# A change to a kernel

A Trainium2 kernel in Tile for eight cores. Each change is traced through the code before it is run; then its result is given, and at the end why.

## The inputs

From the reference program:

~~~python
D_MODEL = 1024
BATCH = 1
SEQ = 512
DEPTH = 2
M_HEADS = 4
M_DH = D_MODEL // M_HEADS
M_W = M_HEADS * M_DH
M_CHUNK = 128
CONV_W = 4
POOL_WINDOWS = (2, 4, 8, 16)
POOL_GROUPS = 4
POOL_W = D_MODEL
POOL_G = POOL_W // POOL_GROUPS
A_HEADS = 8
A_DK = 64
A_DV = 2 * A_DK
A_QK_W = A_HEADS * 2 * A_DK
A_V_W = A_HEADS * A_DV
Q_BLOCK = 128
ROPE_THETA = 10000.0
N_BRANCH = 3
FF = -(-8 * D_MODEL // (3 * 256)) * 256
NORM_EPS = 1e-6
NEG_BIG = -1e30
SPLIT_SIZES = (M_W, M_W, M_W, M_W, M_HEADS, M_HEADS, POOL_W, A_QK_W, A_QK_W, A_V_W, N_BRANCH * D_MODEL)
N_IN = sum(SPLIT_SIZES)
kernel_name = "hybrid_mlstm_pool_diffattn_block"
_drawn_inputs = setup_float32
def setup_float32(seed: int = 0) -> dict:
    key = jax.random.key(0)
    ks = jax.random.split(key, 18)
    f32 = jnp.float32
    def nrm(k, shape, scale):
        return jax.random.normal(k, shape, f32) * scale
    x = nrm(ks[0], (BATCH, SEQ, D_MODEL), 1.0)
    g_mix = 1.0 + nrm(ks[1], (DEPTH, D_MODEL), 0.02)
    w_in = nrm(ks[2], (DEPTH, D_MODEL, N_IN), D_MODEL ** -0.5)
    b_i = nrm(ks[3], (DEPTH, M_HEADS), 0.1)
    b_f = jnp.linspace(3.0, 6.0, M_HEADS, dtype=f32)[None, :] + nrm(ks[4], (DEPTH, M_HEADS), 0.1)
    b_if = jnp.concatenate([b_i, b_f], axis=-1)
    conv_qk = nrm(ks[5], (DEPTH, CONV_W, 2 * M_W), CONV_W ** -0.5)
    w_m_out = nrm(ks[6], (DEPTH, M_W, D_MODEL), M_W ** -0.5)
    w_pool = nrm(ks[7], (DEPTH, POOL_GROUPS, POOL_G, POOL_G), POOL_G ** -0.5)
    pool_scale = 1.0 + nrm(ks[8], (DEPTH, POOL_W), 0.02)
    g_qk = 1.0 + nrm(ks[9], (DEPTH, 2, A_DK), 0.02)
    lam_p = nrm(ks[10], (DEPTH, 4, A_DK), 0.1)
    g_diff_head = 1.0 + nrm(ks[11], (DEPTH, A_DV), 0.02)
    w_diff_out = nrm(ks[12], (DEPTH, A_V_W, D_MODEL), A_V_W ** -0.5)
    w_out = nrm(ks[13], (DEPTH, D_MODEL, D_MODEL), D_MODEL ** -0.5)
    g_ffn = 1.0 + nrm(ks[14], (DEPTH, D_MODEL), 0.02)
    w_gate_up = nrm(ks[15], (DEPTH, D_MODEL, 2 * FF), D_MODEL ** -0.5)
    w_down = nrm(ks[16], (DEPTH, FF, D_MODEL), FF ** -0.5)
    return {"x": x, "g_mix": g_mix, "w_in": w_in, "b_if": b_if, "conv_qk": conv_qk,
            "w_m_out": w_m_out, "w_pool": w_pool, "pool_scale": pool_scale, "g_qk": g_qk,
            "lam_p": lam_p, "g_diff_head": g_diff_head, "w_diff_out": w_diff_out, "w_out": w_out,
            "g_ffn": g_ffn, "w_gate_up": w_gate_up, "w_down": w_down}
def setup_float32(seed=0):
    import zlib
    import numpy as np
    out = dict(_drawn_inputs(seed))
    spreads = {}
    factors = {'pool_scale': 4.774, 'g_qk': 3.693, 'g_diff_head': 5.014, 'g_ffn': 3.064}
    for name, (base, spread) in spreads.items():
        noise = np.random.default_rng([zlib.crc32(name.encode()), seed]).standard_normal(out[name].shape)
        drawn = base * np.exp(spread * noise) if base else spread * noise
        out[name] = __import__('jax').numpy.asarray(drawn.astype(out[name].dtype))
    for name, factor in factors.items():
        out[name] = (out[name] * factor).astype(out[name].dtype)
    return out
def setup_inputs():
    return {k: jnp.asarray(v).astype(jnp.bfloat16) for k, v in setup_float32(0).items()}
~~~

## The kernel

This version passes the check below.

~~~python
import contextlib
import math
import numpy as np
import ml_dtypes
from concourse import mybir, bass
BF = mybir.dt.bfloat16
HF = mybir.dt.float16
F32 = mybir.dt.float32
ALU = mybir.AluOpType
ACTF = mybir.ActivationFunctionType
AX = mybir.AxisListType
D = 1024
S = 512
DEPTH = 2
FF = 2816
FC = FF // 8
EPS = 1e-6
NEG = -1e30
O_MQ, O_MK, O_MV, O_MO, O_IF, O_PU, O_AQ, O_AK, O_AV, O_G = (
    0, 1024, 2048, 3072, 4096, 4104, 5128, 6152, 7176, 8200)
FT = (128, 128, 96)
NH = 2
_z = (np.cos(np.pi * (np.arange(64) + 0.5) / 64) + 1) / 2
LG = [float(c) for c in np.polynomial.polynomial.polyfit(_z, np.log1p(_z), 3)]
HS = S // NH
NB = HS // 128
LEAD = (0.0, 0.0)
def input_shard_spec():
    all8 = ("core_a", "core_b", "hbm")
    return {
        "w_m_out": (None, None, all8),
        "w_diff_out": (None, None, all8),
        "w_out": (None, None, all8),
        "w_down": (None, None, all8),
        "w_pool": (None, ("core_a", "core_b"), None, "hbm"),
        "g_ffn": (None, all8),
        "pool_scale": (None, all8),
    }
def _consts():
    p = np.arange(128)
    ident = np.eye(128, dtype=np.float32)
    mask = np.where(p[None, :] > p[:, None], NEG, 0.0).astype(np.float32)
    perm = np.zeros((128, 128), np.float32)
    partner = (p // 64) * 64 + (p % 64 + 32) % 64
    perm[partner, p] = 1.0
    bones = (p[:, None] // 64 == p[None, :] // 64).astype(np.float32) / 64.0
    bf = np.concatenate([ident, mask, perm, bones, np.ones((128, 128), np.float32)], 1)
    half = 32
    inv = 10000.0 ** (-np.arange(half, dtype=np.float32) / half)
    ang = np.arange(S, dtype=np.float32)[None, :] * inv.astype(np.float32)[p % 32][:, None]
    cos = np.cos(ang)
    sin = np.sin(ang) * np.where(p % 64 < 32, -1.0, 1.0)[:, None]
    tri = (p[:, None] <= p[None, :]).astype(np.float32)
    ones = np.ones((128, 128), np.float32)
    pmask = np.where(p[:, None] > p[None, :], 1e30, 0.0)
    f32 = np.concatenate([ident, tri, ones, pmask], 1).astype(np.float32)
    cs = np.concatenate([cos, sin], 1).astype(np.float16)
    band = np.zeros((4, 128, 272), np.float32)
    for g, w in enumerate((2, 4, 8, 16)):
        inw = (p[:, None] <= p[None, :]) & (p[:, None] > p[None, :] - w)
        cnt = np.minimum(p + 1, w).astype(np.float32)
        band[g, :, 0:128] = inw / cnt[None, :] - ident
        band[g, :, 128:256] = inw / float(w) - ident
        t = np.arange(16)
        band[g, :, 256:272] = (p[:, None] > t[None, :] + 128 - w) / float(w)
    return bf.astype(ml_dtypes.bfloat16), f32, cs, band.reshape(512, 272).astype(ml_dtypes.bfloat16)
class _Tile:
    def __init__(self, rec, pool, shape, dt, tag, bufs, name, psum):
        self.rec, self.pool, self.shape, self.dt, self.tag, self.bufs, self.name, self.psum = rec, pool, list(shape), dt, tag, bufs, name, psum
        self.real, self.hist, self.users = None, [], 0
        self.slot = (id(pool), tag)
        rec.cap[self.slot] = max(bufs, rec.cap.get(self.slot, 0))
    def get(self):
        if self.real is None:
            self.real = self.pool.tile(self.shape, self.dt, tag=self.tag, bufs=self.bufs, name=self.name)
        return self.real
    def __getitem__(self, idx):
        ix = idx if isinstance(idx, tuple) else (idx,)
        reg = []
        for d, n in enumerate(self.shape):
            i = ix[d] if d < len(ix) else slice(None)
            if isinstance(i, slice):
                lo, hi, _ = i.indices(n)
            elif isinstance(i, int):
                lo, hi = i, i + 1
            else:
                lo, hi = 0, n
            reg.append((lo, hi))
        return _Ap(self, (("__getitem__", (idx,), {}),), tuple(reg))
class _Ap:
    def __init__(self, base, chain, reg):
        self.base, self.chain, self.reg = base, chain, reg
    def get(self):
        v = self.base.get()
        for m, a, k in self.chain:
            v = getattr(v, m)(*a, **k)
        return v
    def __getitem__(self, idx):
        return _Ap(self.base, self.chain + (("__getitem__", (idx,), {}),), self.reg)
    def __getattr__(self, m):
        if m.startswith("_"):
            raise AttributeError(m)
        return lambda *a, **k: _Ap(self.base, self.chain + ((m, a, k),), self.reg)
    @property
    def cols(self):
        n = 1
        for lo, hi in self.reg[1:]:
            n *= hi - lo
        return n
    @property
    def bytes(self):
        return self.cols * (self.reg[0][1] - self.reg[0][0]) * (4 if self.base.dt == F32 else 2)
class _Op:
    __slots__ = ("i", "eng", "dur", "lat", "dma", "emit", "preds", "succs", "tiles", "cp", "start", "end", "left", "ready", "lead")
class _Recorder:
    HOP = 0.19
    SAME = {"pe": 0.0, "dve": 0.13, "act": 0.12, "pool": 0.12, "sp": 0.0}
    def __init__(self):
        self.ops, self.cap, self.lead = [], {}, 0.0
    def add(self, eng, dur, emit, reads, writes, lat=0.0, dma=0.0):
        o = _Op()
        o.i, o.eng, o.dur, o.lat, o.dma, o.emit = len(self.ops), eng, dur, lat, dma, emit
        o.preds, o.succs, o.tiles = {}, [], []
        o.lead = self.lead
        for aps, wr in ((reads, False), (writes, True)):
            for a in aps:
                if not isinstance(a, _Ap):
                    continue
                t = a.base
                reg = None if (t.psum and eng == "pe" and wr) else a.reg
                keep = []
                for p, preg, pwr in t.hist:
                    hit = (wr or pwr) and (reg is None or preg is None or all(x[0] < y[1] and y[0] < x[1] for x, y in zip(reg, preg)))
                    if hit and p is not o:
                        o.preds[p.i] = o.preds.get(p.i, False) or pwr
                    inside = wr and hit and p is not o and (reg is None or (preg is not None and all(
                        x[0] <= y[0] and y[1] <= x[1] for x, y in zip(reg, preg))))
                    if not inside:
                        keep.append((p, preg, pwr))
                keep.append((o, reg, wr))
                t.hist = keep
                if t not in o.tiles:
                    o.tiles.append(t)
                    t.users += 1
        self.ops.append(o)
        return o
    def schedule(self):
        import heapq
        ops = self.ops
        for o in ops:
            for p in o.preds:
                ops[p].succs.append(o.i)
        for o in reversed(ops):
            o.cp = max([0.0] + [ops[s].cp + (self.HOP if ops[s].eng != o.eng else self.SAME[o.eng]) for s in o.succs]) + o.dur + o.lat + o.dma
        engs = ["pe", "dve", "act", "pool", "sp"]
        free = {e: 0.0 for e in engs}
        dma_free = 0.0
        waiting = {e: [] for e in engs}
        for o in ops:
            o.left, o.ready = len(o.preds), 0.0
        events = [0.0]
        pend = []
        for o in ops:
            if not o.left:
                heapq.heappush(pend, (0.0, o.i))
        used = {}
        live, freeing = {}, []
        done, order, now = 0, [], 0.0
        n = len(ops)
        while len(order) < n:
            while pend and pend[0][0] <= now + 1e-9:
                _, i = heapq.heappop(pend)
                heapq.heappush(waiting[ops[i].eng], (-ops[i].cp - ops[i].lead, i))
            while freeing and freeing[0][0] <= now + 1e-9:
                _, _, slot = heapq.heappop(freeing)
                used[slot] -= 1
            moved = False
            for e in engs:
                if free[e] > now + 1e-9:
                    continue
                skipped = []
                while waiting[e]:
                    pr, i = heapq.heappop(waiting[e])
                    o = ops[i]
                    need = [t for t in o.tiles if id(t) not in live]
                    cnt = {}
                    for t in need:
                        cnt[t.slot] = cnt.get(t.slot, 0) + 1
                    if any(used.get(s, 0) + c > self.cap[s] for s, c in cnt.items()):
                        skipped.append((pr, i))
                        continue
                    for t in need:
                        live[id(t)] = t.users
                        used[t.slot] = used.get(t.slot, 0) + 1
                    o.start = now
                    free[e] = now + o.dur
                    end = now + o.dur + o.lat
                    if o.dma:
                        b = max(now + o.dur + o.lat * 0.5, dma_free)
                        dma_free = b + o.dma
                        end = dma_free + o.lat * 0.5
                    o.end = end
                    order.append(o)
                    moved = True
                    for t in o.tiles:
                        live[id(t)] -= 1
                        if live[id(t)] == 0:
                            heapq.heappush(freeing, (end + self.HOP, id(t), t.slot))
                    for s in o.succs:
                        q = ops[s]
                        hop = self.SAME[e] if q.eng == e and not o.dma else self.HOP
                        q.ready = max(q.ready, end + hop)
                        q.left -= 1
                        if not q.left:
                            heapq.heappush(pend, (q.ready, q.i))
                    break
                for x in skipped:
                    heapq.heappush(waiting[e], x)
            if moved:
                continue
            nxt = [f for f in free.values() if f > now + 1e-9]
            if pend:
                nxt.append(pend[0][0])
            if freeing:
                nxt.append(freeing[0][0])
            nxt = [x for x in nxt if x > now + 1e-9]
            assert nxt, "no instruction can start: a tag has too few buffers"
            now = min(nxt)
        self.order = sorted(order, key=lambda o: (o.start, o.i))
        return max(o.end for o in ops)
    def emit(self):
        for o in self.order:
            o.emit()
class _Pool:
    def __init__(self, rec, pool, psum=False):
        self.rec, self.pool, self.psum, self.n = rec, pool, psum, 0
    def tile(self, shape, dt, tag=None, bufs=1, name=None):
        self.n += 1
        return _Tile(self.rec, self.pool, shape, dt, tag or f"{name}_{self.n}", bufs, name, self.psum)
def _real(v):
    return v.get() if isinstance(v, _Ap) else v
class _Engine:
    def __init__(self, rec, name, eng):
        self.rec, self.name, self.eng = rec, name, eng
    def cost(self, m, out, ins_):
        n = out.cols
        if self.name == "act":
            return 0.055 + n * 0.00083
        if self.name == "pool":
            return 0.35 + 0.16 * n if m == "tensor_tensor" and n < 64 else 0.1 + n * 0.0022
        if self.name == "dve":
            if m == "reduce_max" or m == "reduce_sum":
                n = max(a.cols for a in ins_)
            if m == "tensor_tensor_scan":
                return 0.07 + n * 0.0021
            fast = not out.base.psum and not any(a.base.psum for a in ins_) and m not in ("scalar_tensor_tensor", "reduce_max", "reduce_sum")
            return 0.067 + n * (0.00055 if fast else 0.00104)
        raise ValueError(self.name)
    def __getattr__(self, m):
        def call(*args, **kw):
            vals = list(args) + list(kw.values())
            out = kw["out"] if "out" in kw else args[0]
            outs = [out] + ([kw["accum_out"]] if "accum_out" in kw else [])
            ins_ = [v for v in vals if isinstance(v, _Ap) and not any(v is o for o in outs)]
            if any(v is out for v in (list(args[1:]) + [x for k, x in kw.items() if k != "out"])):
                ins_.append(out)
            dur = self.cost(m, out, ins_) + (0.09 if "accum_out" in kw else 0.0)
            def emit():
                getattr(self.eng, m)(*[_real(a) for a in args], **{k: _real(v) for k, v in kw.items()})
            self.rec.add(self.name, dur, emit, ins_, outs)
        return call
class _Tensor:
    def __init__(self, rec, eng):
        self.rec, self.eng = rec, eng
    def transpose(self, out, in_, ident):
        f32 = in_.base.dt == F32
        self.rec.add("pe", 0.24 if f32 else 0.067, lambda: self.eng.transpose(_real(out), _real(in_), _real(ident)), [in_, ident], [out])
    def group(self, out, pairs, start=True, stop=True, unit=4):
        n = len(pairs)
        for c0 in range(0, n, unit):
            part = list(range(c0, min(n, c0 + unit)))
            f32 = pairs[c0][0].base.dt == F32
            cols = max(out.cols, 32)
            dur = len(part) * max(0.026, cols * 0.000513 * (4 if f32 else 1))
            def emit(part=part):
                for i in part:
                    self.eng.matmul(_real(out), lhsT=_real(pairs[i][0]), rhs=_real(pairs[i][1]), start=start and i == 0, stop=stop and i == n - 1)
            self.rec.add("pe", dur, emit, [a for i in part for a in pairs[i]], [out])
class _Sync:
    def __init__(self, rec, eng):
        self.rec, self.eng = rec, eng
    def dma_start(self, out, in_, slow=False):
        ap = out if isinstance(out, _Ap) else in_
        cost = max(0.02, ap.bytes / (180e3 if slow else 360e3))
        self.rec.add("sp", 0.4, lambda: self.eng.dma_start(out=_real(out), in_=_real(in_)), [in_], [out], lat=1.8, dma=cost)
class _Nc:
    def __init__(self, rec, nc):
        self.vector, self.scalar, self.gpsimd = (_Engine(rec, n, e) for n, e in (("dve", nc.vector), ("act", nc.scalar), ("pool", nc.gpsimd)))
        self.tensor, self.sync = _Tensor(rec, nc.tensor), _Sync(rec, nc.sync)
def kernel(tc, ins, outs):
    nc = tc.nc
    out = outs[0]
    cbf, cf32, ccs, cband = _consts()
    d_bf = nc.inline_tensor(cbf, name="k_cbf")
    d_f32 = nc.inline_tensor(cf32, name="k_cf32")
    d_cs = nc.inline_tensor(ccs, name="k_cs")
    d_band = nc.inline_tensor(cband, name="k_band")
    lam_init = [0.8 - 0.6 * math.exp(-0.3 * l) for l in range(DEPTH)]
    pid = nc.sync.partition_id()
    vpid = nc.vector.partition_id()
    own = bass.ds(pid * 128, 128)
    nc.scalar.preload_act_table_set("exp_and_others")
    core = nc
    with contextlib.ExitStack() as es:
        rec = _Recorder()
        cp, wp, rp, ap, ap2 = (_Pool(rec, es.enter_context(tc.sbuf_pool(name=n, bufs=1))) for n in ("const", "wts", "remote", "act", "act2"))
        pp = _Pool(rec, es.enter_context(tc.psum_pool(name="psum", bufs=1)), psum=True)
        nc = _Nc(rec, core)
        epsc = cp.tile([128, 1], F32, name="epsc")
        nc.vector.memset(epsc[:], math.log(2.0))
        mhalf = cp.tile([128, 8], F32, name="mhalf")
        nc.vector.memset(mhalf[:], -0.5)
        lab = ["st"]
        def psum(tag, shape, dt=F32):
            tag = tag[:-1]
            return pp.tile(shape, dt, tag=tag, bufs={"mm": 5, "x": 3}[tag], name="ps_" + lab[0])
        R = {}
        for h in range(NH):
            for nms in (("o", "f0"), ("hm", "f1"), ("mg", "xb"), ("xa",), ("f2",)):
                t = rp.tile([128, 8, HS], BF, name=f"r_{nms[0]}{h}")
                for nm in nms:
                    R[nm, h] = t
            for nm in ("sa", "sb"):
                R[nm, h] = rp.tile([128, 8, NB], F32, name=f"r_{nm}{h}")
        kb = cp.tile([128, 640], BF, name="kb")
        x_sb = [wp.tile([128, NB, D], BF, tag=("w_wg", "w_wu")[h], name=f"x_sb{h}") for h in range(NH)]
        x_own = ap.tile([128, 4, 128], BF, name="x_own")
        kf = cp.tile([128, 512], F32, name="kf")
        cs16 = cp.tile([128, 2 * S], HF, name="cs16")
        band = cp.tile([128, 272], BF, name="band")
        vr = cp.tile([32, 128], BF, name="vr")
        cvr = cp.tile([8, 2, 256], BF, name="cvr")
        lamp = cp.tile([128, DEPTH, 4, 64], BF, name="lamp")
        bif = cp.tile([128, DEPTH, 8], BF, name="bif")
        x_in = ins["x"]
        xv = x_in[0].rearrange("(b p) c -> p b c", p=128)
        nc.vector.memset(vr[:], 0.0)
        nc.sync.dma_start(out=kb[:, 0:128], in_=d_bf[:, 0:128])
        nc.sync.dma_start(out=vr[0:8, :], in_=ins["g_mix"][0, :].rearrange("(k p) -> k p", p=128))
        nc.sync.dma_start(out=x_sb[0][:], in_=xv[:, 0:2, :])
        gq = ins["g_qk"].rearrange("l q e -> (l q) e")
        nc.sync.dma_start(out=vr[16:20, :].rearrange("a (c e) -> a c e", c=2), in_=gq.unsqueeze(1).to_broadcast([4, 2, 64]))
        vsw = vr[20:24, :].rearrange("a (c h e) -> a c h e", c=2, h=2)
        for hh in range(2):
            nc.sync.dma_start(out=vsw[:, :, hh, :], in_=gq[:, (1 - hh) * 32:(2 - hh) * 32].unsqueeze(1).to_broadcast([4, 2, 32]))
        hda = (pid // 2) * 256
        nc.sync.dma_start(out=cvr[:], in_=ins["conv_qk"].rearrange("l j (q c) -> (l j) q c", q=2)[:, :, bass.ds(hda, 256)])
        def small_loads():
            nc.sync.dma_start(out=lamp[:].rearrange("p l a b -> p (l a b)"),
                                in_=ins["lam_p"].rearrange("l a b -> (l a b)").unsqueeze(0).to_broadcast([128, DEPTH * 256]))
            nc.sync.dma_start(out=bif[:].rearrange("p l a -> p (l a)"),
                                in_=ins["b_if"].rearrange("l a -> (l a)").unsqueeze(0).to_broadcast([128, DEPTH * 8]))
            nc.sync.dma_start(out=vr[8:9, :], in_=ins["g_mix"][1:2, bass.ds(pid * 128, 128)])
            nc.sync.dma_start(out=vr[9:11, :], in_=ins["g_ffn"][:, :])
            nc.sync.dma_start(out=vr[11:13, :], in_=ins["pool_scale"][:, :])
            nc.sync.dma_start(out=vr[13:15, :], in_=ins["g_diff_head"][:, :])
        ident, maskb, perm, bones, onesb = (kb[:, i * 128:(i + 1) * 128] for i in range(5))
        identf, trif, onesf, pmask = (kf[:, i * 128:(i + 1) * 128] for i in range(4))
        cosf, sinf = cs16[:, 0:S], cs16[:, S:2 * S]
        W = [dict() for _ in range(DEPTH)]
        def wload(l, nm, shape, src, rearr=True):
            t = wp.tile(shape, BF, tag="w_" + nm, name=f"w_{nm}")
            nc.sync.dma_start(out=t[:], in_=src, slow=shape[2] <= 128)
            W[l][nm] = t
        def load_layer_in(l):
            win = ins["w_in"][l].rearrange("(k p) c -> p k c", p=128)
            hd = (pid // 2) * 256
            wload(l, "if8", [128, 8, 8], win[:, :, O_IF:O_IF + 8])
            wload(l, "aq", [128, 8, 128], win[:, :, bass.ds(pid * 128 + O_AQ, 128)])
            wload(l, "ak", [128, 8, 128], win[:, :, bass.ds(pid * 128 + O_AK, 128)])
            if l == 0:
                nc.sync.dma_start(out=kb[:, 128:640], in_=d_bf[:, 128:640])
                nc.sync.dma_start(out=x_sb[1][:], in_=xv[:, 2:4, :])
                nc.sync.dma_start(out=cs16[:], in_=d_cs[:, :])
                nc.sync.dma_start(out=kf[:], in_=d_f32[:, :])
            wload(l, "mq", [128, 8, 256], win[:, :, bass.ds(hd + O_MQ, 256)])
            wload(l, "mk", [128, 8, 256], win[:, :, bass.ds(hd + O_MK, 256)])
            wload(l, "av", [128, 8, 128], win[:, :, bass.ds(pid * 128 + O_AV, 128)])
            wload(l, "pu", [128, 8, 256], win[:, :, bass.ds(hd + O_PU, 256)])
            wload(l, "mv", [128, 8, 128], win[:, :, bass.ds(pid * 128 + O_MV, 128)])
            wload(l, "mo", [128, 8, 128], win[:, :, bass.ds(pid * 128 + O_MO, 128)])
            for g in range(3):
                wload(l, f"g{g}", [128, 8, 128], win[:, :, bass.ds(pid * 128 + O_G + 1024 * g, 128)])
            if l == 0:
                nc.sync.dma_start(out=band[:], in_=d_band[bass.ds((pid // 2) * 128, 128), :])
                nc.sync.dma_start(out=x_own[:], in_=xv[:, :, own])
        def load_layer_rest(l):
            wload(l, "wp", [128, 2, 128], ins["w_pool"][l, 0].rearrange("(k p) c -> p k c", p=128))
            for nm, key in (("wd", "w_diff_out"), ("wm", "w_m_out"), ("wo", "w_out")):
                wload(l, nm, [128, 8, 128], ins[key][l].rearrange("(k p) c -> p k c", p=128))
            wgu = ins["w_gate_up"][l].rearrange("(k p) c -> p k c", p=128)
            wload(l, "wg", [128, 8, FC], wgu[:, :, bass.ds(pid * FC, FC)])
            wload(l, "wu", [128, 8, FC], wgu[:, :, bass.ds(pid * FC + FF, FC)])
            wdn = ins["w_down"][l].rearrange("(r f) c -> f r c", f=FC)
            for i, n in enumerate(FT):
                t = wp.tile([128, 8, 128], BF, tag=f"w_dn{i}", name=f"w_dn{i}")
                nc.sync.dma_start(out=t[0:n], in_=wdn[i * 128:i * 128 + n], slow=True)
                W[l][f"dn{i}"] = t
        load_layer_in(0)
        small_loads()
        load_layer_rest(0)
        sem_i = [0]
        def bcast(dst, src, pat):
            def emit():
                s = cc.sems[sem_i[0]]
                sem_i[0] += 1
                inc = cc.remote_dma_broadcast_einops(dst.get(), src.get(), remote_sem=s, repeat=pat)
                cc.wait_inc(s, inc, acquire=[dst.get()])
            rec.add("pool", 0.4, emit, [src], [dst], lat=0.7, dma=max(0.1, src.bytes * 8 / 360e3))
        def mmg(o, pairs, after=None, start=True, stop=True):
            nc.tensor.group(o, pairs, start, stop)
        vc = cp.tile([128, 64], F32, name="vc")
        tp = psum("x1", [128, 64], BF)
        lst = nc.tensor.transpose(tp[:, 0:8], vr[0:8, :], ident[0:8, 0:8])
        nc.vector.tensor_copy(vc[:, 0:8], tp[:, 0:8])
        tp = psum("x1", [128, 64], BF)
        nc.tensor.transpose(tp[:, 0:32], vr[:], ident[0:32, 0:32])
        nc.vector.tensor_copy(vc[:, 8:24], tp[:, 8:24])
        tp = psum("x1", [128, 64], BF)
        for ti in range(4):
            nc.tensor.transpose(tp[:, ti * 8:ti * 8 + 8], cvr[:, ti // 2, (ti % 2) * 128:(ti % 2) * 128 + 128], ident[0:8, 0:8])
        nc.vector.tensor_copy(vc[:, 24:56], tp[:, 0:32])
        def vcol(i):
            return vc[:, i:i + 1]
        kfull = ap.tile([128, S], HF, name="kfull")
        qz = ap.tile([128, 2, S], HF, name="qz")
        ub = ap.tile([128, 4, S + 4], BF, name="ub")
        mqk = ap.tile([128, 4, S], BF, name="mqk")
        tok = ap.tile([128, 4, 514], BF, name="tok")
        Mb = ap.tile([128, S], F32, name="Mb")
        acol = ap.tile([128, 4], F32, name="acol")
        lfp = ap.tile([128, 5], F32, name="lfp")
        nc.gpsimd.memset(qz[:], 0.0)
        nc.gpsimd.memset(ub[:, :, 0:3], 0.0)
        nc.gpsimd.memset(tok[:, :, 512:514], 2.0)
        nc.gpsimd.memset(lfp[:], 0.0)
        T_AV, T_PU, T_MV = 0, 128, 384
        hT0 = [ap.tile([128, 8, HS], HF, name=f"hT0{h}") for h in range(NH)]
        vss0 = [ap.tile([128, NB], F32, name=f"vss0{h}") for h in range(NH)]
        lab[0] = "x0"
        for h in range(NH):
            for kp in range(4):
                tp = psum(f"mm{h}", [128, 2, HS], BF)
                for kk in range(2):
                    for b in range(NB):
                        k = 2 * kp + kk
                        nc.tensor.transpose(tp[:, kk, b * 128:(b + 1) * 128], x_sb[h][:, b, k * 128:(k + 1) * 128], ident)
                for kk in range(2):
                    k = 2 * kp + kk
                    if kk == 0:
                        nc.vector.tensor_scalar_mul(hT0[h][:, k, :], tp[:, kk, :], vcol(k))
                    else:
                        nc.scalar.activation(hT0[h][:, k, :], tp[:, kk, :], ACTF.Copy, scale=vcol(k))
            for b in range(NB):
                nc.scalar.activation(wp.tile([128, D], BF, tag="w_dn0", name="junk")[:], x_sb[h][:, b, :], ACTF.Square, accum_out=vss0[h][:, b:b + 1])
        lprod = ap2.tile([128, 2 * DEPTH, 64], F32, tag="f2k1", bufs=3, name="lprod")
        lv = lamp[:].rearrange("p l (a two) b -> p (l a) two b", two=2)
        lsum = cp.tile([128, 2 * DEPTH], F32, name="lsum")
        lexp = cp.tile([128, 2 * DEPTH], F32, name="lexp")
        nlam = cp.tile([128, DEPTH], F32, name="nlam")
        gdh = cp.tile([128, DEPTH], F32, name="gdh")
        def lam_prep():
            nc.vector.tensor_mul(lprod[:], lv[:, :, 0, :], lv[:, :, 1, :])
            nc.vector.reduce_sum(lsum[:], lprod[:], axis=AX.X)
            nc.scalar.activation(lexp[:], lsum[:], ACTF.Exp)
            for l in range(DEPTH):
                nc.vector.scalar_tensor_tensor(nlam[:, l:l + 1], in0=lexp[:, 2 * l + 1:2 * l + 2], scalar=-lam_init[l],
                                               in1=lexp[:, 2 * l:2 * l + 1], op0=ALU.add, op1=ALU.subtract)
                nc.vector.tensor_scalar_mul(gdh[:, l:l + 1], vcol(13 + l), 1.0 - lam_init[l])
        lam_prep()
        xres = [None] * NH
        def x_own_prep(h):
            lab[0] = "xown"
            tp = psum(f"x{h}", [128, HS], BF)
            for b in range(NB):
                nc.tensor.transpose(tp[:, b * 128:(b + 1) * 128], x_own[:, h * NB + b, :], ident)
            xres[h] = ap.tile([128, HS], F32, tag=f"xres{h}", bufs=2, name="xres")
            nc.vector.tensor_copy(xres[h][:], tp[:])
        L = [dict() for _ in range(DEPTH)]
        def T(h, tag, shape, dt=F32, bufs=1):
            return ap2.tile(shape, dt, tag=f"{tag}{h}", bufs=bufs, name=f"{tag}{h}")
        def layer_prep(l):
            st = L[l]
            cg = ap.tile([128, 2, S], HF, tag="cosg", bufs=2, name="cosg")
            sg = ap.tile([128, 2, S], HF, tag="sing", bufs=2, name="sing")
            eng = nc.vector if l == 0 else nc.gpsimd
            for qk, sc in ((0, 0.125), (1, 1.0)):
                eng.tensor_scalar(cg[:, qk, :], cosf, vcol(16 + 2 * l + qk), sc, ALU.mult, ALU.mult)
                eng.tensor_scalar(sg[:, qk, :], sinf, vcol(20 + 2 * l + qk), sc, ALU.mult, ALU.mult)
            st["cg"], st["sg"] = cg, sg
            dg = ap.tile([128, 4, 4, 128], BF, tag="diag", bufs=1, name="diag")
            for ti in range(4):
                for j in range(4):
                    eng.tensor_scalar(dg[:, ti, j, :], ident, vcol(24 + 8 * ti + 4 * l + j), None, ALU.mult)
            st["dg"] = dg
            wif = ap.tile([128, 8, 2], BF, tag="wif", bufs=2, name="wif")
            if8 = W[l]["if8"]
            bi = ap.tile([128, 2], F32, tag="bi", bufs=2, name="bi")
            for c in range(2):
                nc.vector.tensor_copy(wif[:, :, c:c + 1], if8[:, :, bass.ds((vpid // 2) + 4 * c, 1)])
                nc.vector.tensor_copy(bi[:, c:c + 1], bif[:, l, bass.ds((vpid // 2) + 4 * c, 1)])
            st["wif"], st["bi"] = wif, bi
        def norm_scale(h, nm, ss=None):
            v = T(h, nm + "v", [128, NB])
            if ss is None:
                ssum = T(h, nm + "s", [128, NB])
                nc.vector.reduce_sum(ssum[:], R[nm, h][:].rearrange("p r b -> p b r"), axis=AX.X)
            else:
                ssum = ss
            nc.vector.tensor_scalar(v[:], ssum[:], 1.0 / D, EPS, ALU.mult, ALU.add)
            rc = T(h, nm + "r", [128, NB])
            nc.gpsimd.tensor_tensor(rc[:], v[:], mhalf[:, 0:NB], ALU.pow)
            rh = T(h, nm + "h", [128, NB], HF)
            nc.vector.tensor_copy(rh[:], rc[:])
            rbp = psum(f"x{h}", [128, HS])
            lst = None
            for b in range(NB):
                lst = mmg(rbp[:, b * 128:(b + 1) * 128], [(rh[:, b:b + 1].to_broadcast([128, 128]), ident)], after=lst)
            rb = T(h, nm + "b", [128, HS])
            nc.scalar.copy(rb[:], rbp[:])
            return v, rc, rb
        def gate_scalars(l, h, X, rc):
            lab[0] = f"gsc{l}{h}"
            st = L[l]
            ps = psum(f"x{h}", [128, NB, 2])
            lst = None
            for b in range(NB):
                lst = mmg(ps[:, b, :], [(X[:, k, b * 128:(b + 1) * 128], st["wif"][:, k, :]) for k in range(8)], after=lst)
            iff = T(h, "iff", [128, NB, 2])
            for b in range(NB):
                nc.vector.scalar_tensor_tensor(iff[:, b, :], in0=ps[:, b, :], scalar=rc[:, b:b + 1], in1=st["bi"][:], op0=ALU.mult, op1=ALU.add)
            na = T(h, "na", [128, NB])
            nc.vector.scalar_tensor_tensor(na[:], in0=iff[:, :, 1], scalar=-1.0, in1=iff[:, :, 1], op0=ALU.mult, op1=ALU.min)
            nc.scalar.activation(na[:], na[:], ACTF.Exp)
            zz, y0, ee, nm_ = (T(h, f"lg{i}", [128, NB]) for i in range(4))
            nc.vector.tensor_scalar(y0[:], na[:], LG[3], LG[2], ALU.mult, ALU.add)
            nc.vector.tensor_scalar_add(zz[:], na[:], 1.0)
            for cfi in (1, 0):
                nc.vector.tensor_mul(y0[:], y0[:], na[:])
                nc.vector.tensor_scalar_add(y0[:], y0[:], LG[cfi])
            nc.scalar.activation(ee[:], y0[:], ACTF.Exp)
            nc.vector.tensor_sub(nm_[:], zz[:], ee[:])
            nc.vector.tensor_add(ee[:], zz[:], ee[:])
            nc.vector.reciprocal(ee[:], ee[:])
            nc.vector.scalar_tensor_tensor(nm_[:], in0=nm_[:], scalar=2.0, in1=ee[:], op0=ALU.mult, op1=ALU.mult)
            nc.vector.tensor_add(na[:], y0[:], nm_[:])
            lf = T(h, "lf", [128, NB])
            nc.vector.scalar_tensor_tensor(lf[:], in0=iff[:, :, 1], scalar=0.0, in1=na[:], op0=ALU.min, op1=ALU.subtract)
            for b in range(NB):
                gb = h * NB + b
                nc.vector.tensor_add(lfp[:, gb + 1:gb + 2], lfp[:, gb:gb + 1], lf[:, b:b + 1])
            fp = psum(f"x{h}", [128, NB])
            mmg(fp[:], [(trif, lf[:]), (onesf, lfp[:, h * NB:h * NB + NB])])
            fc = T(h, "fc", [128, NB])
            nc.vector.tensor_copy(fc[:], fp[:])
            ac = acol[:, h * NB:(h + 1) * NB]
            nc.vector.tensor_sub(ac, iff[:, :, 0], fp[:])
            ab = psum(f"x{h}", [128, HS])
            lst = None
            for b in range(NB):
                lst = mmg(ab[:, b * 128:(b + 1) * 128], [(ac[:, b:b + 1].to_broadcast([128, 128]), identf)], after=lst)
            abs_ = T(h, "abs", [128, HS])
            nc.scalar.copy(abs_[:], ab[:])
            init = NEG if h == 0 else Mb[:, h * HS - 1:h * HS]
            nc.vector.tensor_tensor_scan(Mb[:, h * HS:(h + 1) * HS], abs_[:], abs_[:], init, ALU.max, ALU.max)
            mc = psum(f"x{h}", [128, NB])
            lst = None
            for b in range(NB):
                lst = mmg(mc[:, b:b + 1], [(Mb[:, h * HS + b * 128:h * HS + (b + 1) * 128], identf[:, 0:1])], after=lst)
            em = T(h, "em", [128, NB])
            nc.vector.tensor_add(em[:], fc[:], mc[:])
            nc.scalar.activation(em[:], em[:], ACTF.Exp, scale=-1.0, bias=epsc[:])
            pts = []
            for j in range((h + 1) * NB):
                t0 = max(j * 128, h * HS)
                n = (h + 1) * HS - t0
                pt = T(h, f"pt{j}", [128, HS])
                if j >= h * NB:
                    nc.vector.scalar_tensor_tensor(pt[:, 0:128], in0=Mb[:, t0:t0 + 128], scalar=acol[:, j:j + 1],
                                                   in1=pmask, op0=ALU.subtract, op1=ALU.add)
                    if n > 128:
                        nc.vector.tensor_scalar(pt[:, 128:n], Mb[:, t0 + 128:t0 + n], acol[:, j:j + 1], None, ALU.subtract)
                    nc.scalar.activation(pt[:, 0:n], pt[:, 0:n], ACTF.Exp, scale=-1.0)
                else:
                    nc.scalar.activation(pt[:, 0:n], Mb[:, t0:t0 + n], ACTF.Exp, scale=-1.0, bias=acol[:, j:j + 1])
                pts.append(pt)
            st["em", h], st["pt", h] = em, pts
        def attn_qk(l, h, X, v):
            lab[0] = f"aqk{l}{h}"
            st, w = L[l], W[l]
            cs = slice(h * HS, (h + 1) * HS)
            ps = psum(f"mm{h}", [128, 2, HS])
            lst = mmg(ps[:, 0, :], [(w["aq"][:, k, :], X[:, k, :]) for k in range(8)])
            mmg(ps[:, 1, :], [(w["ak"][:, k, :], X[:, k, :]) for k in range(8)], after=lst)
            qb = T(h, "qb", [128, 2, HS], HF)
            sq = T(h, "sq", [128, 2, HS], BF)
            nc.scalar.activation(sq[:], ps[:], ACTF.Square)
            nc.scalar.copy(qb[:], ps[:])
            t1 = T(h, "f2k", [128, 2, HS], F32, 3)
            nc.vector.tensor_mul(t1[:], ps[:], st["cg"][:, :, cs])
            sp = psum(f"x{h}", [128, 2, NB, 2])
            lst = None
            for qk in range(2):
                for b in range(NB):
                    lst = mmg(sp[:, qk, b, :], [(sq[:, qk, b * 128:(b + 1) * 128], bones[:, 0:65:64])], after=lst)
            rp_ = psum(f"mm{h}", [128, 2, HS])
            mmg(rp_[:], [(perm, qb[:])])
            rsq = T(h, "rsq", [128, 2, NB, 2])
            for qk in (1, 0):
                nc.vector.scalar_tensor_tensor(rsq[:, qk], in0=v[:].unsqueeze(2).to_broadcast([128, NB, 2]),
                                               scalar=EPS, in1=sp[:, qk], op0=ALU.mult, op1=ALU.add)
                fl = rsq[:, qk].rearrange("p b c -> p (b c)")
                nc.gpsimd.tensor_tensor(fl, fl, mhalf[:, 0:2 * NB], ALU.pow)
            st["rq", h] = rsq
            rhi = T(h, "rhi", [128, NB, 2, 64], BF)
            rlo = T(h, "rlo", [128, NB, 2, 64], BF)
            rbc = rsq[:, 1].unsqueeze(3).to_broadcast([128, NB, 2, 64])
            nc.vector.tensor_copy(rhi[:], rbc)
            nc.vector.tensor_sub(rlo[:], rbc, rhi[:])
            kr = psum(f"x{h}", [128, HS])
            lst = None
            for b in range(NB):
                lst = mmg(kr[:, b * 128:(b + 1) * 128],
                          [(r[:, b].rearrange("p c e -> p (c e)"), ident) for r in (rhi, rlo)], after=lst)
            t2 = T(h, "f2k", [128, 2, HS], F32, 3)
            nc.vector.tensor_mul(t2[:], rp_[:], st["sg"][:, :, cs])
            for c in range(2):
                prt = slice(c * 64, (c + 1) * 64)
                nc.vector.tensor_add(qz[prt, c, cs], t1[prt, 0, :], t2[prt, 0, :])
            nc.vector.tensor_add(t1[:, 1, :], t1[:, 1, :], t2[:, 1, :])
            nc.vector.tensor_mul(kfull[:, cs], t1[:, 1, :], kr[:])
        def mqk_conv(l, h, X, rb):
            lab[0] = f"mqk{l}{h}"
            st, w = L[l], W[l]
            cs = slice(h * HS, (h + 1) * HS)
            for qk, nm in ((0, "mq"), (1, "mk")):
                ps = psum(f"mm{h}", [128, 2, HS])
                lst = None
                for i in range(2):
                    lst = mmg(ps[:, i, :], [(w[nm][:, k, i * 128:(i + 1) * 128], X[:, k, :]) for k in range(8)], after=lst)
                nc.vector.tensor_mul(ub[:, 2 * qk:2 * qk + 2, 3 + h * HS:3 + (h + 1) * HS], ps[:], rb[:].unsqueeze(1).to_broadcast([128, 2, HS]))
                pc = psum(f"mm{h}", [128, 2, HS])
                lst = None
                for i in range(2):
                    ti = 2 * qk + i
                    lst = mmg(pc[:, i, :], [(st["dg"][:, ti, j, :], ub[:, ti, h * HS + j:h * HS + j + HS]) for j in range(4)], after=lst)
                th = T(h, "f2k", [128, 2, HS], F32, 3)
                nc.scalar.activation(th[:], pc[:], ACTF.Tanh, scale=0.5)
                nc.vector.scalar_tensor_tensor(mqk[:, 2 * qk:2 * qk + 2, cs], in0=th[:], scalar=1.0, in1=pc[:], op0=ALU.add, op1=ALU.mult)
        def token_major(l, h, X, rc):
            lab[0] = f"tok{l}{h}"
            w = W[l]
            for b in range(NB):
                gb = h * NB + b
                ps = psum(f"mm{h}", [128, 512])
                lst = None
                for o0, nm, n in ((T_AV, "av", 128), (T_PU, "pu", 256), (T_MV, "mv", 128)):
                    lst = mmg(ps[:, o0:o0 + n], [(X[:, k, b * 128:(b + 1) * 128], w[nm][:, k, :]) for k in range(8)], after=lst)
                nc.scalar.activation(tok[:, gb, 0:512], ps[:], ACTF.Copy, scale=rc[:, b:b + 1])
        def gates(l, h, X, rb, nms):
            lab[0] = f"gat{l}{h}"
            st, w = L[l], W[l]
            ps = psum(f"mm{h}", [128, 2, HS])
            lst = None
            for i, nm in enumerate(nms):
                lst = mmg(ps[:, i, :], [(w[nm][:, k, :], X[:, k, :]) for k in range(8)], after=lst)
            t = T(h, "tg_" + nms[0], [128, 2, HS])
            nc.vector.tensor_mul(t[:], ps[:], rb[:].unsqueeze(1).to_broadcast([128, 2, HS]))
            nc.scalar.activation(t[:], t[:], ACTF.Tanh, scale=0.5)
            for i, nm in enumerate(nms):
                st["tm", nm, h] = t[:, i, :]
        def mlstm(l, h):
            lab[0] = f"mls{l}{h}"
            st = L[l]
            pts, em = st["pt", h], st["em", h]
            sws = []
            for j in range((h + 1) * NB):
                t0 = max(j * 128, h * HS)
                n = (h + 1) * HS - t0
                sp = psum(f"x{h}", [128, HS])
                mmg(sp[:, 0:n], [(mqk[:, 2 + i, j * 128:(j + 1) * 128], mqk[:, i, t0:t0 + n]) for i in range(2)])
                sw = T(h, f"sw{j}", [128, HS], BF)
                nc.vector.scalar_tensor_tensor(sw[:, 0:n], in0=sp[:, 0:n], scalar=1.0 / 64.0, in1=pts[j][:, 0:n], op0=ALU.mult, op1=ALU.mult)
                sws.append((sw, t0))
            hb = T(h, "hb", [128, NB, 128], BF)
            for b in range(NB):
                gb = h * NB + b
                pv = psum(f"x{h}", [128, 130])
                mmg(pv[:], [(sws[j][0][:, gb * 128 - sws[j][1]:gb * 128 - sws[j][1] + 128], tok[:, j, T_MV:T_MV + 130]) for j in range(gb + 1)])
                rec = T(h, f"rec{b}", [128, 1])
                nc.vector.tensor_scalar_mul(rec[:], pv[:, 128:129], -1.0)
                nc.vector.scalar_tensor_tensor(rec[:], in0=pv[:, 128:129], scalar=em[:, b:b + 1], in1=rec[:], op0=ALU.max, op1=ALU.max)
                nc.vector.reciprocal(rec[:], rec[:])
                nc.scalar.activation(hb[:, b, :], pv[:, 0:128], ACTF.Copy, scale=rec[:])
            tp = psum(f"x{h}", [128, HS], BF)
            for b in range(NB):
                nc.tensor.transpose(tp[:, b * 128:(b + 1) * 128], hb[:, b, :], ident)
            hg = T(h, "hg", [128, HS], BF)
            nc.vector.scalar_tensor_tensor(hg[:], in0=st["tm", "mo", h], scalar=1.0, in1=tp[:], op0=ALU.add, op1=ALU.mult)
            bcast(R["hm", h][:], hg[:], "R p f -> S p R f")
        def diff(l, h):
            lab[0] = f"dif{l}{h}"
            st = L[l]
            ob = T(h, "ob", [128, NB, 128], BF)
            e0 = T(h, "e0", [128, NB])
            pv = None
            for b in range(NB):
                gb = h * NB + b
                n = (gb + 1) * 128
                pc, rr = [], []
                for c in range(2):
                    sp = psum(f"x{h}", [128, 512])
                    lst = mmg(sp[:, 0:n], [(qz[:, c, gb * 128:n], kfull[:, 0:n])], stop=False)
                    mmg(sp[:, gb * 128:n], [(ident, maskb)], after=lst, start=False)
                    nm = T(h, f"nm{c}{b}", [128, 1])
                    rq = st["rq", h][:, 0, b, c:c + 1]
                    nc.vector.reduce_max(nm[:], sp[:, 0:n], axis=AX.X, negate=True)
                    nc.vector.tensor_mul(nm[:], nm[:], rq)
                    p = T(h, f"p{c}", [128, (h + 1) * HS], BF)
                    r = T(h, f"r{c}{b}", [128, 1])
                    nc.scalar.activation(p[:, 0:n], sp[:, 0:n], ACTF.Exp, bias=nm[:], scale=rq, accum_out=r[:])
                    pc.append(p)
                    rr.append(r)
                ra = T(h, f"ra{b}", [128, 1])
                nc.vector.reciprocal(ra[:], rr[1][:])
                nc.vector.scalar_tensor_tensor(ra[:], in0=rr[0][:], scalar=nlam[:, l:l + 1], in1=ra[:], op0=ALU.mult, op1=ALU.mult)
                a = T(h, "a", [128, (h + 1) * HS], BF)
                nc.vector.scalar_tensor_tensor(a[:, 0:n], in0=pc[1][:, 0:n], scalar=ra[:], in1=pc[0][:, 0:n], op0=ALU.mult, op1=ALU.add)
                tp = psum(f"x{h}", [128, 512], BF)
                for j in range(gb + 1):
                    nc.tensor.transpose(tp[:, j * 128:(j + 1) * 128], a[:, j * 128:(j + 1) * 128], ident)
                at = T(h, "at", [128, (h + 1) * HS], BF)
                nc.scalar.copy(at[:, 0:n], tp[:, 0:n])
                pv = psum(f"x{h}", [128, 128])
                mmg(pv[:], [(at[:, j * 128:(j + 1) * 128], tok[:, j, T_AV:T_AV + 128]) for j in range(gb + 1)])
                pvs = T(h, "pvs", [128, 128])
                nc.scalar.copy(pvs[:], pv[:])
                so = T(h, f"so{b}", [128, 1])
                jk = T(h, "jk", [128, 128], BF)
                nc.scalar.activation(jk[:], pvs[:], ACTF.Square, accum_out=so[:])
                eb = e0[:, b:b + 1]
                nc.vector.scalar_tensor_tensor(eb, in0=rr[0][:], scalar=128.0 * EPS, in1=rr[0][:], op0=ALU.mult, op1=ALU.mult)
                nc.vector.tensor_scalar(eb, eb, so[:], 1.0 / 128.0, ALU.add, ALU.mult)
                nc.gpsimd.tensor_tensor(eb, eb, mhalf[:, 0:1], ALU.pow)
                nc.vector.tensor_scalar_mul(ob[:, b, :], pvs[:], eb)
            tp = psum(f"x{h}", [128, HS], BF)
            for b in range(NB):
                nc.tensor.transpose(tp[:, b * 128:(b + 1) * 128], ob[:, b, :], ident)
            og = T(h, "og", [128, HS], BF)
            nc.vector.tensor_scalar_mul(og[:], tp[:], gdh[:, l:l + 1])
            bcast(R["o", h][:], og[:], "R p f -> S p R f")
        def poolmix(l, h):
            lab[0] = f"pool{l}{h}"
            st, w = L[l], W[l]
            pl = psum(f"mm{h}", [128, 2, HS])
            lst = None
            for c in range(2):
                for b in range(NB):
                    gb = h * NB + b
                    dgm = band[:, 0:128] if gb == 0 else band[:, 128:256]
                    c0 = T_PU + c * 128
                    lst = mmg(pl[:, c, b * 128:(b + 1) * 128], [(tok[:, gb, c0:c0 + 128], dgm)], after=lst, stop=gb == 0)
                    if gb > 0:
                        lst = mmg(pl[:, c, b * 128:b * 128 + 16], [(tok[:, gb - 1, c0:c0 + 128], band[:, 256:272])], after=lst, start=False)
            pd = T(h, "sq", [128, 2, HS], BF)
            nc.scalar.copy(pd[:], pl[:])
            yp = psum(f"mm{h}", [128, HS])
            mmg(yp[:], [(w["wp"][:, c, :], pd[:, c, :]) for c in range(2)])
            ys = T(h, "pt0", [128, HS])
            nc.scalar.activation(ys[:], yp[:], ACTF.Copy, scale=vcol(11 + l))
            m2 = T(h, "m2", [128, HS])
            nc.vector.scalar_tensor_tensor(m2[:], in0=st["tm", "g1", h], scalar=1.0, in1=ys[:], op0=ALU.add, op1=ALU.mult)
            st["m2", h] = m2
        def merge(l, h):
            lab[0] = f"mrg{l}{h}"
            st, w = L[l], W[l]
            acc = st["m2", h]
            for nm, wn, g in (("o", "wd", "g2"), ("hm", "wm", "g0")):
                yp = psum(f"mm{h}", [128, HS])
                mmg(yp[:], [(w[wn][:, k, :], R[nm, h][:, k, :]) for k in range(8)])
                m = T(h, "pt1" if nm == "o" else "pt0", [128, HS])
                nc.vector.scalar_tensor_tensor(m[:], in0=st["tm", g, h], scalar=1.0, in1=yp[:], op0=ALU.add, op1=ALU.mult)
                acc2 = T(h, "mga" if nm == "hm" else "abs", [128, HS], BF if nm == "hm" else F32)
                nc.vector.tensor_add(acc2[:], acc[:], m[:])
                acc = acc2
            bcast(R["mg", h][:], acc[:], "R p f -> S p R f")
        def resid(h, ps, gcol, rx, rsq):
            xn = ap.tile([128, HS], F32, tag=f"xres{h}", bufs=2, name="xres")
            nc.vector.scalar_tensor_tensor(xn[:], in0=ps[:], scalar=0.5, in1=xres[h][:], op0=ALU.mult, op1=ALU.add)
            xres[h] = xn
            xg = T(h, "xg", [128, HS], BF)
            nc.vector.tensor_scalar_mul(xg[:], xn[:], gcol)
            bcast(R[rx, h][:], xg[:], "R p f -> S p R f")
            sq = T(h, "xsq", [128, HS], BF)
            nc.scalar.activation(sq[:], xn[:], ACTF.Square)
            sp = psum(f"x{h}", [128, NB])
            lst = None
            for b in range(NB):
                lst = mmg(sp[:, b:b + 1], [(sq[:, b * 128:(b + 1) * 128], onesb[:, 0:1])], after=lst)
            row = T(h, "ss" + rx, [128, NB])
            nc.vector.tensor_copy(row[:], sp[:])
            bcast(R[rsq, h][:], row[:], "R p f -> S p R f")
        def outproj(l, h):
            lab[0] = f"out{l}{h}"
            ps = psum(f"mm{h}", [128, HS])
            mmg(ps[:], [(W[l]["wo"][:, k, :], R["mg", h][:, k, :]) for k in range(8)])
            resid(h, ps, vcol(9 + l), "xa", "sa")
        def ffn(l, h):
            lab[0] = f"ffn{l}{h}"
            w = W[l]
            X = R["xa", h]
            _, _, rb = norm_scale(h, "sa")
            for i, n in enumerate(FT):
                ps = psum(f"mm{h}", [128, 2, HS])
                lst = mmg(ps[0:n, 0, :], [(w["wg"][:, k, i * 128:i * 128 + n], X[:, k, :]) for k in range(8)])
                mmg(ps[0:n, 1, :], [(w["wu"][:, k, i * 128:i * 128 + n], X[:, k, :]) for k in range(8)], after=lst)
                gu = T(h, "f2k", [128, 2, HS], F32, 3)
                nc.vector.tensor_mul(gu[0:n], ps[0:n], rb[0:n].unsqueeze(1).to_broadcast([n, 2, HS]))
                th = T(h, "pt1", [128, HS])
                nc.scalar.activation(th[0:n], gu[0:n, 0, :], ACTF.Tanh, scale=0.5)
                nc.vector.scalar_tensor_tensor(th[0:n], in0=th[0:n], scalar=1.0, in1=gu[0:n, 0, :], op0=ALU.add, op1=ALU.mult)
                f = T(h, f"ff{i}", [128, HS], BF)
                nc.vector.tensor_mul(f[0:n], th[0:n], gu[0:n, 1, :])
                bcast(R[f"f{i}", h][0:n], f[0:n], "R p f -> S p R f")
        def down(l, h):
            lab[0] = f"dwn{l}{h}"
            w = W[l]
            if l < DEPTH - 1:
                ps = psum(f"mm{h}", [128, HS])
                mmg(ps[:], [(w[f"dn{i}"][0:n, r, :], R[f"f{i}", h][0:n, r, :]) for i, n in enumerate(FT) for r in range(8)])
                resid(h, ps, vcol(8), "xb", "sb")
                return
            tp = psum(f"x{h}", [128, NB, 128])
            for b in range(NB):
                nc.tensor.transpose(tp[:, b, :], xres[h][:, b * 128:(b + 1) * 128], identf)
            xt = T(h, "pt0", [128, NB, 128])
            nc.scalar.copy(xt[:], tp[:])
            ps = psum(f"mm{h}", [128, NB, 128])
            lst = None
            for b in range(NB):
                lst = mmg(ps[:, b, :], [(R[f"f{i}", h][0:n, r, b * 128:(b + 1) * 128], w[f"dn{i}"][0:n, r, :])
                                        for i, n in enumerate(FT) for r in range(8)], after=lst)
            ot = T(h, "ot", [128, NB, 128], BF)
            nc.vector.scalar_tensor_tensor(ot[:], in0=ps[:], scalar=0.5, in1=xt[:], op0=ALU.mult, op1=ALU.add)
            dst = R["xb", h][:].rearrange("p r (b c) -> p (r b c)", b=NB).rearrange("p (b r c) -> p b r c", b=NB, r=8)
            bcast(dst, ot[:], "R p b c -> S p b R c")
            for b in range(NB):
                nc.sync.dma_start(out=out[0, h * HS + b * 128:h * HS + (b + 1) * 128, :],
                                  in_=dst[:, b].rearrange("p r c -> p (r c)"))
        for l in range(DEPTH):
            if l > 0:
                load_layer_in(l)
                load_layer_rest(l)
            layer_prep(l)
            for h in range(NH):
                X = hT0[h] if l == 0 else R["xb", h]
                lab[0] = f"nrm{l}{h}"
                rec.lead = LEAD[l] * (1 - h)
                v, rc, rb = norm_scale(h, "sb", vss0[h] if l == 0 else None)
                attn_qk(l, h, X, v)
                gate_scalars(l, h, X, rc)
                mqk_conv(l, h, X, rb)
                token_major(l, h, X, rc)
                diff(l, h)
                gates(l, h, X, rb, ("mo", "g0"))
                mlstm(l, h)
                gates(l, h, X, rb, ("g1", "g2"))
                poolmix(l, h)
                if l == 0:
                    x_own_prep(h)
                merge(l, h)
                outproj(l, h)
                ffn(l, h)
                down(l, h)
        for t in R.values():
            t.get()
        cc = es.enter_context(tc.collective(
            replica_groups=[list(range(8))], shared_outs=[t.get()[:] for t in {id(t): t for t in R.values()}.values()], sems=46))
        rec.schedule()
        with tc.manual_schedule():
            rec.emit()
~~~

## The check

Each version is built for the chip and then run in the instruction-level simulator with its race detector on. The run must end, and the outputs must be finite and agree with the reference within bounds. A version can fail by a data race, a semaphore race, a deadlock, NaN or inf, wrong values, a read of memory that it has not written, or a refusal by the build. The simulator fills memory that was never written with NaN and refuses most reads of bytes that still belong to an earlier tile. Tile gives a tile its slot at its first write; tiles of one tag take their slots in the order in which the code first writes them, while other ready work may be reordered; a deadlock over slots is found when the kernel is built. The race detector takes semaphore waits and drains, with what follows from them, as order. Queue order serves between TensorE's matmuls and transposes, except in the row-tile case below; on another engine it does not order a compute instruction's write after an earlier compute instruction's read, whatever the distance. It also counts as data races, when nothing orders them, two engines on one PSUM bank and 32-partition quadrant, reads included; two matmuls from different row tiles of one tiling mode into one bank and quadrant; and two Pool instructions in which different Q7 cores both read or both write the same 16 partitions, the cores being counted from each operand's start partition. A wait on an engine's compute instruction covers its earlier compute instructions. Most reads of SBUF or PSUM bytes last written under another tensor's name are refused, padding included.

## Change 1, to the kernel above

~~~diff
--- before.py
+++ after.py
@@ -24,7 +24,7 @@
 LG = [float(c) for c in np.polynomial.polynomial.polyfit(_z, np.log1p(_z), 3)]
 HS = S // NH
 NB = HS // 128
-LEAD = (0.0, 0.0)
+LEAD = (5.0, 5.0)
 def input_shard_spec():
     all8 = ("core_a", "core_b", "hbm")
     return {
@@ -326,7 +326,7 @@
             return pp.tile(shape, dt, tag=tag, bufs={"mm": 5, "x": 3}[tag], name="ps_" + lab[0])
         R = {}
         for h in range(NH):
-            for nms in (("o", "f0"), ("hm", "f1"), ("mg", "xb"), ("xa",), ("f2",)):
+            for nms in (("o", "f0"), ("hm", "f1"), ("mg", "f2"), ("xa", "xb")):
                 t = rp.tile([128, 8, HS], BF, name=f"r_{nms[0]}{h}")
                 for nm in nms:
                     R[nm, h] = t
~~~

### Trace

1. Hunk one sets `LEAD` from `(0.0, 0.0)` to `(5.0, 5.0)`. It enters only `rec.lead = LEAD[l] * (1 - h)`, so half-0 operations of both layers gain 5 in the key `-ops[i].cp - ops[i].lead`. Hunk two regroups the remote tiles: `mg` now shares with `f2` (was `xb`), and `xa` shares with `xb`. Pairs o/f0 and hm/f1 stay.

2. Space and names. Remote tiles per half go from five [128, 8, 256] BF to four, 4096 bytes per partition each, so 8 KiB is freed. `shared_outs` removes duplicates by `id(t)`, giving 8 large tiles plus 4 small ones. Each pair is a single tile object, so no byte has two tensor names. Broadcasts number 10 per half in layer 0 and 9 in layer 1, 38 in all against `sems=46`. Each uses a fresh semaphore.

3. Local dependences. `add` keeps history per tile object, so both names share it. The f2 write is `R[f"f{i}", h][0:n]` with n=96, which does not contain mg's 0..128 reads; those stay in `hist` as predecessors. down reads only `[0:n]` of f2, so it never sees partitions 96..127 of stale mg.

4. Across cores, may core A's f2 land on core B while B still reads mg? A's f2 comes from matmuls over `X = R["xa", h]`, which need xa from all eight cores. B's xa is `xg`, computed from `xn`, which reads the outproj PSUM group over all eight k of mg. B's mg reads therefore end before B sends xa, and A waits for that. Layer 0 and layer 1 behave alike.

5. Layer 1 mg over layer 0 f2: A's mg needs o and hm from every core. B's layer 1 o derives from B's gathered xb, and every sender emitted xb after its 24-matmul down group had read f0, f1 and f2. The f2 reads are closed.

6. xb over xa, layer 0: does every read of xa precede? The readers are the gate and up groups for i=0,1,2. Each f_i multiplies both halves of the PSUM tile, and A's down needs f0, f1 and f2 from all cores. B's last f2 follows B's last xa read. The layer 1 result uses the same `dst` in `R["xb", h]` and is sent after the same three gathers; the output DMAs then read it and nothing overwrites it.

7. xa over xb, layer 1, is the new long-lived pair: xb is X for the whole mixing stage. Readers are aq and ak (to diff, o), gate_scalars (to `pts`, `em`, hm), mq and mk (to hm), token_major for both blocks (to o, hm and m2), and gates mo, g0, g1, g2. `merge` consumes o, hm, m2, g2 and g0, while g1 enters m2 and mo enters hg. So B's mg follows every X read on B. A's xa follows outproj over mg from all eight. The halves use separate tiles, so h=1 reads touch nothing of h=0.

8. Can the lead break the order? Dependences come from program order in `add`, before any priority applies. Only the choice among ready operations changes, and the emitted list is identical on all cores, so the Pool waits line up.

9. Can the lead exhaust slots? Only PSUM "mm" (5) and "x" (3) are shared by both halves; the `ap2` tags carry h. Suspect: mm filled by half-1 mqk and gate groups waiting on `rb`, whose `rbp` needs x, while half-0 `kr` holds x waiting for `rp_` in mm. kr0 takes one x bank; the others hold scores or gate sums, which vector or scalar work releases without mm, so rbp gets a bank. Second suspect: hg's `tp` holds x until the mo gate passes through mm. That is at most one bank per half, leaving a third.

10. Single-buffer tags inside a half, such as `p0`/`p1` over the two blocks or `abs` between gate_scalars and merge, have order hazards. Both users there carry the same lead, so their relative keys are unchanged; only resource timing moves. gate_scalars' `abs_` stands well ahead of merge's, which waits for the whole of diff. The schedule cannot be fully executed by hand, so a small chance of the assertion remains.

11. Weighing: every re-paired buffer has an all-core gather between its last old read and its next write. The riskiest access is layer 1 xa over xb, closed by `merge` consuming every product of X before `bcast(R["mg", h][:], ...)`. What remains is a slot stall from the altered priority, which looks unlikely. The forecast is a pass.

Verdict before the run: it passes the check (chance of passing: 85 in 100).

### Result

The version passed the check.

## Why change 1 passed

A near version failed with a data race:

~~~text
concourse.bass_interp.WorkerRaceCondition: Worker process crashed during simulation: 1 (exit code 1), 2 (exit code 1), 3 (exit code 1), 4 (exit code 1), 5 (exit code 1), 6 (exit code 1), 7 (exit code 1), 8 (exit code 1)
Worker 1 raised bass_rust.RaceCondition: Multi-core race on r_mg0_119: prior op issued by core 0, current op issued by core 6 (detected on core 0)
WRITE(r_mg0_119) without proper synchronization with prior op READ(r_mg0_119) which is core 0 PE instruction #2088, but this WRITE is only synchronized with core 0 PE instructions through #1986.
[cut]
~~~

From that version to this one:

~~~diff
--- before.py
+++ after.py
@@ -327,5 +327,5 @@
         R = {}
         for h in range(NH):
-            for nms in (("o", "f0"), ("hm", "f1"), ("mg", "xb"), ("xa",), ("f2",)):
+            for nms in (("o", "f0"), ("hm", "f1"), ("mg", "f2"), ("xa", "xb")):
                 t = rp.tile([128, 8, HS], BF, name=f"r_{nms[0]}{h}")
                 for nm in nms:
~~~

The riskiest pair is `("xa", "xb")`. In layer 1, xb is `X` for the whole mixing stage, and its last readers may be the `gates(l, h, X, rb, ("g1", "g2"))` matmuls. The results of g1 and g2 stay on the core: they reach only its own `m2` and `merge`. So o and hm gathered from a core do not show that these reads are done, but mg does. A peer's xa comes from `outproj`, which multiplies `R["mg", h]` from all eight cores. Each core's mg follows its `merge`, which consumes `m2` and `st["tm", g, h]`. That chain orders the new write in dataflow, whatever the schedule.

The near version kept `("mg", "xb")`. There a peer's layer 1 mg overwrites xb after waiting, of the other cores' layer 1 data, only for o and hm. The message fits: core 6's write to `r_mg0` is ordered after core 0's PE instructions only through #1986, and the read is #2088. The message does not name the read, but the code leaves only the g1/g2 matmuls: every other PE read of that tile feeds a gather that the tile's next remote write waits for, or shares its PSUM tile, and the instruction that reads it out, with one that does (pu with av and mv, g0 with mo). The kernel before the change had that pairing too. It was protected likely only by its emission order, with the PE reads ahead of what o and hm cover, and the wait on a PE instruction covers earlier ones.

Now mg overwrites layer 0's f2, whose reads end before the core sends xb. The deciding rule follows from this: a remote overwrite is safe whatever the schedule when the gathers that its writer has waited for together depend on every local read.

On a chip. No chip run of this version is shown, and a pass in the simulator leaves that open.

The trace in hindsight. The forecast was right, and step 7 decided it: it followed g1 into m2 and found `merge` in front of the xa write.

Step 9 is false in "Only PSUM "mm" (5) and "x" (3) are shared by both halves". The `junk` tile of both halves uses tag `w_dn0`, and `diag`, one buffer, serves both halves too.

Step 8 is false in "so the Pool waits line up": `cc.wait_inc` as called in `bcast` executes nothing on Pool, and this core's later reads and writes of the buffer in `acquire=[dst.get()]` wait for the count. Step 8 also has a gap: it considers only dependences in `add`, which holds no edge to a peer's later write. The near version shows that emission order can expose such a race; the new pairing makes it harmless.

The result settles the slot doubts of steps 9 and 10 for this build. Their bank estimates were guesses.

To carry over. When buffers written by peers are paired anew, list every local read of the old contents, including those whose results never leave the core, and check that the writer's inputs depend on all of them, not on engine order.
